# A change to a kernel

A Trainium2 kernel in raw Bass. Each change is traced through the code before it is run; then its result is given, and at the end why.

## The inputs

From the reference program:

~~~python
D_MODEL = 1024
BATCH = 1
SEQ = 512
DEPTH = 2
GRID_W = 64
CTX_LEN = 256
HEAD_DIM = 64
GROUP_W = D_MODEL // 4
A_HEADS = GROUP_W // HEAD_DIM
A_KV = A_HEADS // 2
B_HEADS = GROUP_W // HEAD_DIM
B_KV = B_HEADS // 2
F_CH = 64
F_GROUPS = GROUP_W // F_CH
R_HEADS = GROUP_W // HEAD_DIM
MIX_W = 4 * GROUP_W
Q_BLOCK = 128
WINDOW = 128
RET_CHUNK = 128
ROPE_THETA = 10000.0
FF_DIM = -(-8 * D_MODEL // (3 * 256)) * 256
ALPHA = (2.0 * DEPTH) ** 0.25
BETA = (8.0 * DEPTH) ** -0.25
NORM_EPS = 1e-6
NEG_INF = -1e30
F32 = jnp.float32
SPLITS = (A_HEADS * HEAD_DIM, A_KV * HEAD_DIM, A_KV * HEAD_DIM,
          B_HEADS * HEAD_DIM, B_KV * HEAD_DIM, B_KV * HEAD_DIM,
          F_GROUPS * F_CH,
          GROUP_W, GROUP_W, GROUP_W, GROUP_W)
SPLIT_IDX = tuple(int(i) for i in np.cumsum(SPLITS)[:-1])
IN_W = sum(SPLITS)
kernel_name = 'hybrid_parallel_group_dit_block'
_drawn_inputs = setup_inputs
def setup_inputs(seed: int = 0) -> dict:
    key = jax.random.key(seed)
    ks = jax.random.split(key, 20)
    D = D_MODEL
    def nrm(k, shape, s):
        return jax.random.normal(k, shape, F32) * s
    gamma0 = 1.0 - 2.0 ** (-5.0 - jnp.arange(R_HEADS, dtype=F32))
    decay_logit = jnp.log(gamma0 / (1.0 - gamma0))
    return {
        'x': nrm(ks[0], (BATCH, SEQ, D), 1.0),
        'c': nrm(ks[1], (BATCH, D), 1.0),
        'ctx': nrm(ks[2], (BATCH, CTX_LEN, D), 1.0),
        'c_ctx': nrm(ks[3], (D,), 1.0),
        'w_mod': nrm(ks[4], (DEPTH, D, 6 * D), 0.5 * D ** -0.5),
        'b_mod': nrm(ks[5], (DEPTH, 6 * D), 0.02),
        'w_in': nrm(ks[6], (DEPTH, D, IN_W), D ** -0.5),
        'a_q_norm': 1.0 + nrm(ks[7], (DEPTH, HEAD_DIM), 0.02),
        'a_k_norm': 1.0 + nrm(ks[8], (DEPTH, HEAD_DIM), 0.02),
        'b_sink': nrm(ks[9], (DEPTH, B_HEADS), 0.5),
        'f_mix': nrm(ks[10], (DEPTH, F_GROUPS, F_CH, F_CH), F_CH ** -0.5),
        'r_decay': decay_logit[None, None, :] + nrm(ks[11], (DEPTH, 2, R_HEADS), 0.05),
        'r_gn_w': 1.0 + nrm(ks[12], (DEPTH, GROUP_W), 0.02),
        'w_out': nrm(ks[13], (DEPTH, MIX_W, D), BETA * MIX_W ** -0.5),
        'ln1_w': 1.0 + nrm(ks[14], (DEPTH, D), 0.02),
        'ln1_b': nrm(ks[15], (DEPTH, D), 0.02),
        'w_gate_up': nrm(ks[16], (DEPTH, D, 2 * FF_DIM), D ** -0.5),
        'w_down': nrm(ks[17], (DEPTH, FF_DIM, D), BETA * FF_DIM ** -0.5),
        'ln2_w': 1.0 + nrm(ks[18], (DEPTH, D), 0.02),
        'ln2_b': nrm(ks[19], (DEPTH, D), 0.02),
    }
def setup_inputs(seed=0):
    import zlib
    import numpy as np
    out = dict(_drawn_inputs(seed))
    spreads = {}
    factors = {'ctx': 3.921,
     'c_ctx': 2.954,
     'b_mod': 5.306,
     'a_q_norm': 33.922,
     'a_k_norm': 29.09,
     'b_sink': 25.64,
     'r_gn_w': 51.831}
    for name, (base, spread) in spreads.items():
        noise = np.random.default_rng([zlib.crc32(name.encode()), seed]).standard_normal(out[name].shape)
        drawn = base * np.exp(spread * noise) if base else spread * noise
        out[name] = __import__('jax').numpy.asarray(drawn.astype(out[name].dtype))
    for name, factor in factors.items():
        out[name] = (out[name] * factor).astype(out[name].dtype)
    return out
~~~

## The kernel

This version passes the check below. Parts that the changes do not touch are left out, as marked.

~~~python
from contextlib import ExitStack
import numpy as np
import concourse.bass as bass
from concourse import mybir
ALU = mybir.AluOpType
ACT = mybir.ActivationFunctionType
F32 = mybir.dt.float32
R32 = mybir.dt.float32r
AX = mybir.AxisListType.X
P = 128
D = 1024
DEPTH = 2
CTX, SEQ = 256, 512
TOK = CTX + SEQ
NT = TOK // P
CT = CTX // P
HD = 64
FF = 2816
FC = FF // P
HALF = FC // 2
# ... lines 21 to 43 left out
    for key in order:
# ... lines 45 to 61 left out
    for half, items in FFN_MODS.items():
# ... lines 63 to 70 left out
FFN_WHEN = ffn_plan()
# ... lines 72 to 103 left out
def build(nc, x, c, ctx_in, c_ctx, w_mod, b_mod, w_in, a_q_norm, a_k_norm, b_sink, f_mix, r_decay,
          r_gn_w, w_out, ln1_w, ln1_b, w_gate_up, w_down, ln2_w, ln2_b, out):
    tab = {k: nc.inline_tensor(v, name="tab_" + k)[tuple(slice(None) for _ in v.shape)] for k, v in tables().items()}
    stack = ExitStack()
    with stack:
# ... lines 109 to 116 left out
        X = place("resid", [P, NT, D])
# ... lines 118 to 120 left out
        LO_END = at[0]
        fill_acc = place("fill_acc", [P, 2, 512], offset=LO_END - 12288)
        dft_b = place("dft_b", [P, 2, 512], offset=LO_END - 8192)
# ... lines 124 to 127 left out
        PR = at[0]
        at[0] += 62720
        BR = at[0]
# ... lines 131 to 139 left out
        rope_grid = place("rope_grid", [P, 4, 2, HD], offset=PR + 60160)
        pre = place("pre", [P, NT, 512], offset=BR)
        tmp1 = place("tmp1", [P, 512], offset=BR + 12288)
        tmp2 = place("tmp2", [P, 512], offset=BR + 14336)
# ... lines 144 to 147 left out
        delta = place("delta", [P, 1152], offset=PR + 55296)
# ... lines 149 to 154 left out
        chan = place("chan", [P, 2, P], offset=LO_END - 2048)
        mix_bd = place("mix_bd", [P, 2, P], offset=LO_END - 1024)
# ... lines 157 to 162 left out
        silu_g = place("silu_g", [P, 2, TOK], offset=PR + 33792)
# ... lines 164 to 176 left out
        qk_w = place("qk_w", [P, 2, HD])
# ... lines 178 to 188 left out
        ssq = place("ssq", [P, NT, 6])
        rms = place("rms", [P, NT, 6])
        sink = place("sink", [P, 4])
# ... lines 192 to 197 left out
        sink_r = place("sink_r", [P, 8], R32)
        ones_r = sink_r[:, 4:5]
        sink_lo = place("sink_lo", [P, 8])
        row_pick = sink_lo[:, 4:6]
        silu_warm = place("silu_warm", [P, 1])
        gn_w = place("gn_w", [P, 2])
# ... lines 204 to 206 left out
        ps = stack.enter_context(nc.psum_tensor("ps", [P, 8, 512], F32))
        sems = {}
        def sem(*name):
            key = "_".join(str(n) for n in name)
            if key not in sems:
                sems[key] = stack.enter_context(nc.semaphore(key))
            return sems[key]
# ... lines 214 to 217 left out
        w_hi, w_ready, ring_used, mod_used = sem("w_hi"), sem("w_ready"), sem("ring_used"), sem("mod_used")
        col_out, col_read = sem("col_out"), sem("col_read")
        gate_summed, gate_row_ready, gate_out, gate_read = (sem("gate_summed"), sem("gate_row_ready"), sem("gate_out"),
                                                            sem("gate_read"))
# ... lines 222 to 226 left out
        def tiles_of(l):
            return ALL if l < DEPTH - 1 else LAT
        def block_tiles(l, b):
            return tiles_of(l) if b == 2 else ALL
        def token_parts(l):
            return [(0, 384), (384, 384)] if l < DEPTH - 1 else [(CTX, SEQ)]
        def kv_only(l, b, t):
            return l == DEPTH - 1 and b < 2 and t < CT
# ... lines 235 to 238 left out
        def unit_release_wait(e, u):
            _, n, slots, mods, _ = UNITS[u]
            if n:
                e.wait_ge(w_ready, slots)
# ... lines 243 to 254 left out
        GATE_NO = {(l, seg, i): 4 * l + 2 * s + i for l in range(DEPTH) for s, seg in enumerate(("modG", "modC")) for i in range(2)}
# ... lines 256 to 264 left out
        def acc_wait(e, l, seg, p, n, nt, last_slot):
            if n == nt - 1:
                e.wait_ge(ring_used, last_slot + 1)
            else:
                need(e, seg + "_acc", l, p * (nt - 1) + n + 1)
        def win_last_slot(l, b):
            return SLOT0[(l, "win")] + (8 * b + 7 if b < 4 else 35)
# ... lines 272 to 289 stand in the diff
                return hs_hi[:, s, :], hs_lo[:, s, :]
            s = ((p - 2) * HALF + j) % 8
            return act_hi[:, s, :], act_lo[:, s, :]
        def hid_slot_wait(e, l, p, j):
            n, depth = (p % 2) * HALF + j, 3 if p < 2 else 8
            if n >= depth:
                m = n - depth
                e.wait_ge(ring_used, dn_slot(l, p - p % 2 + m // HALF, m % HALF) + 1)
            elif p >= 2:
                e.wait_ge(ring_used, SLOT0[(l, "gu1")] + 4 * (HALF - 1) + n // 2 + 1)
# ... lines 300 to 332 left out
        def summed_wait(e, item):
            if item in COL_NO:
                e.wait_ge(col_out, COL_NO[item] + 1)
            else:
                e.wait_ge(gate_summed, GATE_NO[item] + 1)
# ... lines 338 to 340 left out
        def ffn_sum_chunk(half, n):
            last = max(f for f in range(HALF) for _, m, _, part in FFN_WHEN[half][f] if m == n and part == 3)
# ... lines 343 to 351 left out
        def wait_low(e, key, n):
            need(e, "low_ready", key, n + 1)
# ... lines 354 to 356 left out
        def signals(name, l):
            if isinstance(l, tuple):
                if name == "low_ready":
                    return 0 if l == (DEPTH - 1, 2) else len(tiles_of(l[0]))
                if name == "h_half":
                    return 0 if l == (DEPTH - 1, 2) else 2
                return len(tiles_of(l[0]))
            nt, blocks = len(tiles_of(l)), [len(block_tiles(l, b)) for b in range(4)]
            n_attn, n_ret, need_ctx = len(attn_pairs(l)), len(ret_items(l)), l < DEPTH - 1
# ... lines 366 to 372 stand in the diff
                "o_norm": n_attn, "o_hi": n_attn, "o_lo": n_attn, "sink_in": 16, "delta_in": 16, "mix_zero": 1, "mix_in": 80, "dft_in": 32,
                "g_done": 1, "g_ready": 1, "ab_done": nt, "ab_ready": nt, "four_done": 4 if need_ctx else 2,
                "four_hi": 4 if need_ctx else 2, "four_lo": 4 if need_ctx else 2, "gn_in": 48,
                "ret_a_ready": n_ret, "ret_b_ready": n_ret, "decayed_ready": 2 * n_ret, "ret_values": n_ret,
                "strip_arg": 4, "strip_exp": 12, "strip_ready": 4, "o_ret_ready": 2, "gn_centred": 2, "gn_x_read": 2,
                "gn_var": 2, "gn_sd_ready": 2, "y_ready": 2, "y_hi": 2, "y_lo": 2, "norm_in": 64, "silu_ready": 2 * HALF, "hid_ready": 2 * HALF,
                "hid_hi": 4 * HALF, "hid_split": 4 * HALF, "wout_read": 2 * nt, "dn_read": 4 * nt,
            }[name]
        def need(e, name, l, n):
            before = NORMS[:NORMS.index(l)] if isinstance(l, tuple) else range(l)
            e.wait_ge(sem(name), n + sum(signals(name, k) for k in before))
# ... lines 384 to 457 left out
        def _(pool):
# ... lines 459 to 471 left out
            for l, seg in ORDER:
                u0, g0 = UNIT0[(l, seg)], SLOT0[(l, seg)]
# ... lines 474 to 486 left out
        def _(pe):
# ... lines 488 to 547 left out
            def mod_gates(l, seg, bank):
                for i in range(2):
                    m, n = GATE_NO[(l, seg, i)], GATE_OUT[(l, seg, i)]
                    pe.wait_ge(gate_row_ready, m + 1)
                    pe.wait_ge(bias_row_in[m % 2], 16 * (m // 2 + 1))
                    for o in range(streams_of((l, seg, i))):
                        if n + o >= 2:
                            pe.wait_ge(gate_read, n + o - 1)
                        nc.tensor.matmul(ps[:, bank + (n + o) % 2, :], sel[:, o:o + 1].to_broadcast([3, P]), mod_row[:, m % 2, :],
                                         start=True, stop=True).then_inc(gate_out, 1)
            def transposes(key, n):
                need(pe, "xn_ready", key, n + 1)
                if n > 0:
                    need(pe, "h_ready", key, n)
                    if shared_modulation(key, n - 1):
                        nt = len(tiles_of(key[0]))
                        need(pe, "h_half", key, signals("h_half", key) - (nt - n))
                for k in range(KC):
                    mm = nc.tensor.transpose(ps[:, 6 + k // 4, (k % 4) * P:(k % 4 + 1) * P], xn[:, n % 2, k * P:(k + 1) * P],
                                             ident[:, :])
                mm.then_inc(sem("xn_T"), 1)
            def project(l):
# ... lines 570 to 582 left out
                if l > 0:
                    for n, t in enumerate(ALL):
                        wait_low(pe, key, n)
                        for j in range(8):
                            pe.wait_ge(w_ready, g + j + 1)
                            s, w = slice(t * P, (t + 1) * P), slice(256 if kv_only(l, 0, t) else 0, 512)
                            mm = product(ps[:, t, w], act_hi[:, j, s], act_lo[:, j, s],
                                         ring_hi[:, (g + j) % RING, w], ring_lo[:, (g + j) % RING, w], j == 0, j == KC - 1)
                            if n == NT - 1:
# ... lines 592 to 599 stand in the diff
                    for j in range(8):
                        pe.wait_ge(w_ready, g + 1)
                        for n, t in enumerate(tiles):
# ... lines 603 to 615 left out
                            if n == len(tiles) - 1:
                                mm.then_inc(ring_used, 1)
# ... lines 618 to 626 left out
                        late = 1 if b == 3 else 2
                        if b > 0 and late <= j < late + len(block_tiles(l, b - 1)):
                            tpose(b - 1, j - late, block_tiles(l, b - 1)[j - late])
                for j in range(4):
                    pe.wait_ge(w_ready, g + 1)
# ... lines 632 to 646 left out
            def attention(l):
# ... lines 648 to 653 left out
                def scores(i):
# ... lines 655 to 669 left out
                    last = [None, None]
# ... lines 671 to 793 left out
            def retention(l):
                items = ret_items(l)
                per = len(items) // 2
                half = [slice(0, HD), slice(HD, P)]
# ... lines 798 to 858 left out
            def last_pass(l, key, tiles, seg, p, g, m, left, ready):
                nt = len(tiles)
                for n, t in enumerate(tiles):
# ... lines 862 to 864 left out
                    for j in range(8):
                        if n == 0:
                            pe.wait_ge(w_ready, g + j + 1)
# ... lines 868 to 872 left out
                        if n == nt - 1:
                            mm.then_inc(ring_used, 1)
# ... lines 875 to 878 left out
            def gate_up(l, fh):
                lo_col, width, parts = (0, 384, 2) if l < DEPTH - 1 else (CTX, 512, 1)
                seg = f"gu{fh}"
                g0 = SLOT0[(l, seg)]
                f0 = fh * HALF
                def chunk(g, f):
# ... lines 885 to 887 left out
                        need(pe, "dn_read", l, 2 * len(tiles_of(l)))
# ... lines 889 to 892 left out
                    for j in range(4):
                        pe.wait_ge(w_ready, g + j + 1)
                        for q in range(2):
                            k = 2 * j + q
                            for gu in range(2):
# ... lines 898 to 935 stand in the diff
                    chunk(g0 + 4 * f, f)
            def down(l, fh):
                tiles = tiles_of(l)
                nt = len(tiles)
                seg_slot = [dn_slot(l, p, 0) for p in range(4)]
                def sums():
                    for n, item in enumerate(FFN_MODS[(l, fh)]):
                        if item in GATE_NO:
                            pe.wait_ge(ffn_mod_used, ffn_units_to((l, fh), n))
                            gate_sums(item, mod_acc_ffn[:, ffn_acc((l, fh), n), :, :], 6 + item[2])
                def piece(p, j, t):
                    g = seg_slot[p] + j
                    a_hi, a_lo = hid_slot(p, j)
                    s = slice(t * P, (t + 1) * P)
                    return product(ps[:, t, :], a_hi[:, s], a_lo[:, s], ring_hi[:, g % RING, :], ring_lo[:, g % RING, :],
                                   j == 0, j == HALF - 1)
                def arrived(p, j):
                    pe.wait_ge(w_ready, seg_slot[p] + j + 1)
                    need(pe, "hid_split", l, p * HALF + j + 1)
                for dh in range(2):
                    p = 2 * fh + dh
# ... lines 957 to 976 stand in the diff
                            for j in range(by_tile):
                                if n == 0:
                                    arrived(p, j)
                                mm = piece(p, j, t)
                                if n == nt - 1:
# ... lines 982 to 987 stand in the diff
                            mm = piece(p, j, t)
                            if n == nt - 1:
                                mm.then_inc(ring_used, 1)
# ... lines 991 to 1016 left out
                need(pe, "qk_read", l, sum(len(block_tiles(l, b)) for b in range(4)))
# ... lines 1018 to 1026 left out
        def _(act):
# ... lines 1028 to 1034 left out
            def mod_gates(l, seg, bank):
                for i, b in enumerate(MOD_BLOCKS[seg]):
                    n = GATE_OUT[(l, seg, i)]
                    for o in range(streams_of((l, seg, i))):
                        act.wait_ge(gate_out, n + o + 1)
                        a.activation(bc[:, o, (b % 2) * 512:(b % 2 + 1) * 512], ps[:, bank + (n + o) % 2, :],
                                     ACT.Copy).then_inc(gate_read, 1)
            def norm_steps(key, tiles):
                last = key == (DEPTH - 1, 2)
# ... lines 1044 to 1080 left out
            def project(l):
                tp = [0]
                def read_T(b, n, t):
# ... lines 1084 to 1098 left out
                    ins.then_inc(sem("qk_read"), 1)
                    tp[0] += 1
                for b in range(4):
                    if 0 < b < 4:
                        if b == 1:
                            for n, t in enumerate(ALL):
                                need(act, "ssq_ready", l, n + 1)
                                h0 = 4 if kv_only(l, 0, t) else 0
                                a.activation(rms[:, t, h0:], ssq[:, t, h0:], ACT.Sqrt, bias=eps[:, :], scale=1.0 / HD).then_inc(sem("rms_sd"), 1)
# ... lines 1108 to 1110 left out
                    for n, t in enumerate(tiles):
                        if n == len(tiles) - 1:
                            act.wait_ge(ring_used, win_last_slot(l, b) + 1)
# ... lines 1114 to 1118 left out
                        if b < 2:
                            a.activation(v_attn["AB"[b]][:, t, :], acc[:, 384:512], ACT.Copy)
                            w = slice(256 if kv_only(l, b, t) else 0, 384)
                            ins = a.activation(pre[:, t, w], acc[:, w], ACT.Copy)
                        elif b == 2:
                            ins = a.activation(pre[:, t, :], acc, ACT.Copy)
                        else:
# ... lines 1126 to 1131 stand in the diff
                        a.activation(silu_warm[:, :], eps[:, :], ACT.Silu)
                act.wait_ge(ring_used, win_last_slot(l, 4) + 1)
                for r, (c0, width) in enumerate(token_parts(l)):
                    for c in range(2):
                        a.activation(gate_ret[:, c, c0:c0 + width], ps[:, 2 * c + r, 0:width], ACT.Silu).then_inc(sem("gate_silu"), 1)
            def attention(l):
# ... lines 1138 to 1172 left out
                def out_hi(i):
                    g, t, b, _ = pairs[i]
# ... lines 1175 to 1189 stand in the diff
                    if 1 <= s < total + 1:
                        read_T(s - 1, 0)
# ... lines 1192 to 1203 left out
            def fourier(l):
# ... lines 1205 to 1210 left out
                for n, t in enumerate(tiles):
                    need(act, "ab_done", l, n + 1)
                    a.activation(four_ab[:, t, :], ps[:, n % 4, :], ACT.Copy,
                                 scale=1.0 if t >= CT else (SEQ / CTX) ** 0.5).then_inc(sem("ab_ready"), 1)
                need(act, "o_hi", l, len(attn_pairs(l)))
                need(act, "o_lo", l, len(attn_pairs(l)))
                act.dma_start(centre[:, :, :], tab["centre"]).then_inc(sem("gn_in"), 16)
                act.wait_ge(sem("lg_set"), 1)
                need(act, "delta_in", l, 16)
                for h in range(4):
                    c, e = divmod(h, 2)
                    a.activation(strip_ctx[c][:, e, :], delta[:, 512:1152], ACT.Exp, scale=lg[:, l, 0, h:h + 1]).then_inc(sem("strip_exp"), 1)
# ... lines 1223 to 1229 left out
                for n in range(4 if need_ctx else 2):
                    ch = n % 2
                    if need_ctx and n < 2:
                        a.activation(act_hi[:, 4 + ch, 0:CTX], ps[:, 5, ch * 256:(ch + 1) * 256], ACT.Copy).then_inc(sem("four_hi"), 1)
                    else:
                        a.activation(act_hi[:, 4 + ch, CTX:TOK], ps[:, 6 + ch, :], ACT.Copy).then_inc(sem("four_hi"), 1)
            def group_norm(l):
                items = ret_items(l)
                live = slice(0 if l < DEPTH - 1 else CTX, TOK)
                def parts(c):
# ... lines 1240 to 1245 left out
                def squares(c):
# ... lines 1247 to 1262 left out
                squares(0)
                deviations(0)
                out_copy(1)
# ... lines 1266 to 1272 stand in the diff
            def hid_high(l, p, j):
                cols = slice(0 if l < DEPTH - 1 else CTX, TOK)
                need(act, "hid_ready", l, p // 2 * HALF + j + 1)
                hid_slot_wait(act, l, p, j)
                a.activation(hid_slot(p, j)[0][:, cols], hid[:, j, cols], ACT.Copy).then_inc(sem("hid_hi"), 1)
            def gate_half(l, fh):
                width, parts = (384, 2) if l < DEPTH - 1 else (512, 1)
                lo_col = 0 if l < DEPTH - 1 else CTX
                g0 = SLOT0[(l, f"gu{fh}")]
                def chunk(f, done, free):
                    e = f % 2
# ... lines 1284 to 1291 stand in the diff
                    for n, (_, u, _, (ml, seg, i), part) in enumerate(units):
                        if (units[n - 2][0] if n >= 2 else -1) != done:
# ... lines 1294 to 1299 left out
                if fh == 1:
                    act.wait_ge(ring_used, g0)
# ... lines 1302 to 1319 left out
            act.dma_start(ident[:, :], tab["ident"]).then_inc(ident_in, 16)
# ... lines 1321 to 1323 left out
            act.dma_start(X[:, 0:CT, :], ctx_in[0].rearrange("(t p) d -> p t d", p=P)).then_inc(x_in[2], 16)
# ... lines 1325 to 1376 left out
            act.wait_ge(sem("start_raw_a"), NT)
            act.wait_ge(sem("start_raw_d"), NT)
# ... lines 1379 to 1381 left out
            start_row_read(2, 6)
            start_row_read(3, 7)
# ... lines 1384 to 1408 stand in the diff
                for i in range(2):
                    gate_rows((l, "modC", i), 6 + i)
                down_hi(l, 0)
                gate_half(l, 1)
# ... lines 1413 to 1418 stand in the diff
        def _(dve):
            v = nc.vector
            step_no = [0]
            def link(ins):
                step_no[0] += 1
                ins.then_inc(sem("dve_step"), 1)
                dve.wait_ge(sem("dve_step"), step_no[0])
            raised = {}
            def done(ins, name):
                raised[name] = raised.get(name, 0) + 1
                ins.then_inc(sem(name), 1)
                dve.wait_ge(sem(name), raised[name])
            def low(dst, src, high):
                return v.tensor_tensor(dst, src, high.bitcast(F32), ALU.subtract)
            def residual(l, seg, p, n, t, nt, last_slot, half, fresh):
                acc_wait(dve, l, seg, p, n, nt, last_slot)
                if seg == "dn" and p + n == 0:
                    dve.wait_ge(gate_read, gates_done(l, "modC"))
# ... lines 1437 to 1439 left out
                if fresh:
                    ins = v.scalar_tensor_tensor(X[:, t, cols], X[:, t, cols], ALPHA, y, ALU.mult, ALU.add)
                else:
                    ins = v.tensor_tensor(X[:, t, cols], X[:, t, cols], y, ALU.add)
# ... lines 1444 to 1448 left out
            def norm_steps(key, tiles, first):
                last = key == (DEPTH - 1, 2)
# ... lines 1451 to 1470 left out
                for step in range(len(tiles) + 3):
                    if step <= len(tiles):
                        low_part(step - 3)
                    for s in (2, 1, 0):
# ... lines 1475 to 1484 left out
                        elif s == 1:
                            if first:
# ... lines 1487 to 1492 left out
                                ins = v.scalar_tensor_tensor(X[:, t, :], X[:, t, :], st[:, t, 15:16], bc[:, 3, :],
# ... lines 1494 to 1499 left out
                            link(half_stats(t, 17, 1))
                            variance(t, 17, "var2")
                        elif s == 2 and not last:
                            need(dve, "sd2", key, n + 1)
                            link(v.reciprocal(st[:, t, 32:33], st[:, t, 31:32]))
# ... lines 1505 to 1510 stand in the diff
                    return q[:, 0:256].rearrange("p (a b d) -> p a b d", a=2, b=2)
                def by_key_head(q):
                    return q[:, 0:256].rearrange("p (b a d) -> p a b d", a=2, b=2)
                def rotate(dst, src, heads, grid, t):
                    table = (rope_grid if grid else rope_seq)[:, t - CT, :, :]
                    s3 = src.rearrange("p (h d) -> p h d", d=HD)
                    axes, part = (2, 16) if grid else (1, 32)
                    n = heads * HD
                    pat = "p (h a s d) -> p h a s d"
# ... lines 1520 to 1523 left out
                    for s in range(2):
                        ins = v.tensor_tensor(t5[:, :, :, s, :], s5[:, :, :, 1 - s, :],
# ... lines 1526 to 1532 left out
                def arrange(b, n, t):
# ... lines 1534 to 1538 left out
                    if kv_only(l, b, t):
                        key = slice(256, 384)
                        if b == 0:
# ... lines 1542 to 1545 left out
                            ins = v.tensor_tensor(o[:, key].rearrange("p (h d) -> p h d", d=HD), tmp1[:, key].rearrange("p (h d) -> p h d", d=HD),
# ... lines 1547 to 1549 left out
                    elif b == 0:
# ... lines 1551 to 1558 left out
                        ins = v.tensor_tensor(dst[:, 256:384].rearrange("p (h d) -> p h d", d=HD),
# ... lines 1560 to 1574 left out
                        else:
                            ins = v.tensor_copy(o, src)
                    else:
# ... lines 1578 to 1599 stand in the diff
            def read_columns(item, bank, col):
                n = streams_of(item)
                dst, bias = col_slots(item)
                dve.wait_ge(col_out, COL_NO[item] + 1)
                done(v.tensor_tensor(dst, ps[:, bank, col:col + 4 * n].rearrange("p (k s) -> p k s", s=n), bias, ALU.add), "col_read")
# ... lines 1605 to 1608 left out
            def ffn_terms(half, f):
                for u, n, item, part in FFN_WHEN[half][f]:
                    acc = mod_acc_ffn[:, ffn_acc(half, n), :, :]
                    dve.wait_ge(ffn_mod_in[u % 2], 16 * (u // 2 + 1))
                    if part == 0:
                        for m in range(n):
                            if ffn_acc(half, m) == ffn_acc(half, n):
                                summed_wait(dve, FFN_MODS[half][m])
# ... lines 1617 to 1623 left out
            def attention(l):
                pairs = attn_pairs(l)
                total = len(pairs)
                def maximum(i, a):
# ... lines 1628 to 1632 left out
                    v.tensor_reduce(negmax[:, m:m + 1], flat[:, 0:n], AX, ALU.max, negate=True).then_inc(sem("neg_ready"), 1)
# ... lines 1634 to 1697 left out
            def retention(l):
# ... lines 1699 to 1701 left out
                def decays(i):
# ... lines 1703 to 1706 left out
                    for a in range(2):
# ... lines 1708 to 1713 left out
                        v.tensor_tensor(decayed[:, i % 2, a, 0:n], ps[:, 2 * (i % 2) + a, 0:n], d,
                                        ALU.mult).then_inc(sem("decayed_ready"), 1)
# ... lines 1716 to 1725 left out
                if l < DEPTH - 1:
                    dve.wait_ge(gate_summed, GATE_NO[(l, "modG", 1)] + 1)
# ... lines 1728 to 1737 left out
            def hid_lows(l, p, js):
                cols = slice(0 if l < DEPTH - 1 else CTX, TOK)
                for j in js:
                    hi_, lo_ = hid_slot(p, j)
                    need(dve, "hid_hi", l, p * HALF + j + 1)
                    done(low(lo_[:, cols], hid[:, j, cols], hi_[:, cols]), "hid_split")
            def up_half(l, fh):
# ... lines 1745 to 1754 stand in the diff
                            if item in COL_NO:
                                dve.wait_ge(col_out, COL_NO[item] + 1)
                        hid_lows(l, 2 * fh, range(4 if fh else 1))
                    need(dve, "silu_ready", l, fh * HALF + f + 1)
                    for n, item in enumerate(FFN_MODS[(l, fh)]):
# ... lines 1760 to 1817 left out
            for k in range(KC):
                if k % 4 == 0:
                    for n in (k // 2, k // 2 + 1):
                        read_columns((0, "modA", START_BLOCKS[n]), (0, 1, 6, 7)[n], 0)
                dve.wait_ge(sem("start_hi"), k + 1)
# ... lines 1823 to 1828 stand in the diff
                project(l)
                attention(l)
                strips(l)
                retention(l)
                dve.wait_ge(gate_read, gates_done(l, "modG"))
                last = SLOT0[(l, "wout")] + 7
# ... lines 1835 to 1837 left out
                def first_1(n, t):
                    residual(l, "wout", 1, n, t, nt, last + 8, 1, True)
                    need(dve, "wout_read", l, nt + n + 1)
                def first_2(n, t):
                    residual(l, "dn", 3, n, t, nt, dn_slot(l, 3, HALF - 1), 1, False)
# ... lines 1843 to 1854 stand in the diff
_OUTS = [((1, SEQ, D), "float32")]
def kernel(**inputs):
# ... lines 1857 to 1873 left out
~~~

## The check

Each version is built for the chip and then run in the instruction-level simulator with its race detector on. The run must end, and the outputs must be finite and agree with the reference within bounds. A version can fail by a data race, a semaphore race, a deadlock, NaN or inf, wrong values, a read of memory that it has not written, or a refusal by the build. The simulator fills memory that was never written with NaN and refuses most reads of bytes that still belong to an earlier tile. The race detector takes semaphore waits and drains, with what follows from them, as order. Queue order serves between TensorE's matmuls and transposes, except in the row-tile case below; on another engine it does not order a compute instruction's write after an earlier compute instruction's read, whatever the distance. It also counts as data races, when nothing orders them, two engines on one PSUM bank and 32-partition quadrant, reads included; two matmuls from different row tiles of one tiling mode into one bank and quadrant; and two Pool instructions in which different Q7 cores both read or both write the same 16 partitions, the cores being counted from each operand's start partition. A wait on an engine's compute instruction covers its earlier compute instructions. Most reads of SBUF or PSUM bytes last written under another tensor's name are refused, padding included.

## Change 1, to the kernel above

~~~diff
--- before.py
+++ after.py
@@ -272,18 +272,20 @@
         def dn_slot(l, p, j):
             return SLOT0[(l, f"dn{p // 2}")] + (p % 2) * HALF + j
         def gate_banks(l, fh, f):
-            parts, e = len(token_parts(l)), f % 2
-            if fh:
-                return (slice(2, 2 + parts), slice(4, 4 + parts)) if e else (slice(6, 6 + parts), slice(0, parts))
-            if (fh, f) == (0, 1):
-                return slice(4, 3 + 2 * parts, 2), slice(5, 4 + 2 * parts, 2)
-            return slice(4 * e, 4 * e + parts), slice(4 * e + 2, 4 * e + 2 + parts)
+            parts = len(token_parts(l))
+            if f % 2:
+                return slice(2, 2 + parts), slice(4, 4 + parts)
+            return slice(6, 6 + parts), slice(0, parts)
+        def gate_acc(l, fh, f, gu):
+            if fh == 0 and f < 2:
+                n_parts = len(tiles_of(l)) // 2
+                return ps[:, f * n_parts:(f + 1) * n_parts, gu * 256:gu * 256 + 256]
+            return ps[:, gate_banks(l, fh, f)[gu], 0:384 if l < DEPTH - 1 else 512]
         def sum_bank(l, fh, f):
             return gate_banks(l, fh, f)[1].stop - 1
-        def half_place(l, f, gu, r):
-            if l < DEPTH - 1:
-                return ps[:, 4 + gu + 2 * r if f else 2 * gu + r, 0:384], slice(r * 384, (r + 1) * 384)
-            return ps[:, 4 + gu if f else 2 * gu, r * 256:(r + 1) * 256], slice(CTX + r * 256, CTX + (r + 1) * 256)
+        def part_place(l, f, gu, r):
+            c0 = r * 256 + (0 if l < DEPTH - 1 else CTX)
+            return ps[:, r + f * len(tiles_of(l)) // 2, gu * 256:gu * 256 + 256], slice(c0, c0 + 256)
         def hid_slot(p, j):
             if p < 2:
                 s = (p * HALF + j) % 3
@@ -366,7 +368,7 @@
             return {
                 "win_acc": sum(blocks) - 4, "gate_silu": 2 * len(token_parts(l)), "wout_acc": 2 * (nt - 1), "dn_acc": 4 * (nt - 1),
                 "pre_ready": sum(blocks), "post_ready": sum(blocks), "qk_T": sum(blocks),
-                "qk_read": sum(blocks), "ssq_ready": NT, "rms_sd": NT, "qkw_in": 32 if l == 0 else 48, "qkw_set": 1, "sink_set": 1,
+                "qk_read": sum(blocks), "ssq_ready": NT, "squares": NT, "rms_sd": NT, "qkw_in": 32 if l == 0 else 48, "qkw_set": 1, "sink_set": 1,
                 "scores_a_ready": n_attn, "scores_b_ready": n_attn, "neg_ready": 2 * n_attn, "probs_ready": 2 * n_attn,
                 "probs_T_done": chunks_to(l, n_attn), "probs_T_act": chunks_to(l, n_attn, (0, 2)),
                 "probs_T_dve": chunks_to(l, n_attn, (1,)), "den_ready": n_attn, "values_done": n_attn, "o_raw_ready": n_attn,
@@ -592,8 +594,8 @@
                                 mm.then_inc(ring_used, 1)
                             elif j == KC - 1:
                                 mm.then_inc(sem("win_acc"), 1)
-                        if 1 <= n < NT - 2:
-                            transposes(key, n + 2)
+                            if (n, j) in ((0, 4), (0, 7), (2, 4)):
+                                transposes(key, {(0, 4): 3, (0, 7): 4, (2, 4): 5}[n, j])
                     g += 8
                 for b in range(1 if l else 0, 4):
                     tiles = block_tiles(l, b)
@@ -898,38 +900,39 @@
                                 w = slice(q * 256 + gu * P, q * 256 + (gu + 1) * P)
                                 wh, wl = ring_hi[:, (g + j) % RING, w], ring_lo[:, (g + j) % RING, w]
                                 for r in range(parts):
+                                    bank = gate_banks(l, fh, f)[gu].start + r
                                     if f == 0 and k == 0 and gu and l < DEPTH - 1:
-                                        need(pe, "dn_read", l, len(tiles_of(l)) + r + 1)
-                                    o = ps[:, gate_banks(l, fh, f)[gu].start + r, 0:width]
+                                        need(pe, "dn_read", l, len(tiles_of(l)) + bank + 1)
+                                    o = ps[:, bank, 0:width]
                                     s = slice(lo_col + r * width, lo_col + (r + 1) * width)
                                     mm = product(o, wh, wl, act_hi[:, k, s], act_lo[:, k, s], k == 0, k == 7)
                         mm.then_inc(ring_used, 1)
-                def half(f, r):
-                    for j in range(4):
-                        g = g0 + 4 * f + j
-                        pe.wait_ge(w_ready, g + 1)
-                        for q in range(2):
-                            k = 2 * j + q
-                            for gu in range(2):
-                                w = slice(q * 256 + gu * P, q * 256 + (gu + 1) * P)
-                                o, s = half_place(l, f, gu, r)
+                def part(f, r, last):
+                    for gu in range(2):
+                        o, s = part_place(l, f, gu, r)
+                        for j in range(4):
+                            g = g0 + 4 * f + j
+                            pe.wait_ge(w_ready, g + 1)
+                            for k in (2 * j, 2 * j + 1):
+                                w = slice(k % 2 * 256 + gu * P, k % 2 * 256 + (gu + 1) * P)
                                 mm = product(o, ring_hi[:, g % RING, w], ring_lo[:, g % RING, w], act_hi[:, k, s], act_lo[:, k, s],
                                              k == 0, k == 7)
-                        if r:
-                            mm.then_inc(ring_used, 1)
+                            if last and gu:
+                                mm.then_inc(ring_used, 1)
                 if fh == 0:
                     key, nt = (l, 1), len(tiles_of(l))
-                    for n in range(nt - 3, nt // 2 + 1):
+                    n_parts = nt // 2
+                    for n in ([1, 2] if n_parts == 2 else []):
                         transposes(key, n)
-                    for f in range(2):
-                        wait_low(pe, key, nt // 2 - 1)
-                        need(pe, "wout_read", l, 2 * nt if f else nt + nt // 2)
-                        half(f, 0)
-                        if nt // 2 + 1 + f < nt:
-                            transposes(key, nt // 2 + 1 + f)
-                    wait_low(pe, key, nt - 1)
-                    for f in range(2):
-                        half(f, 1)
+                    rest = list(range(3, nt))
+                    steps = [(f, r) for r in range(n_parts) for f in range(2)]
+                    for f, r in steps:
+                        if f == 0:
+                            wait_low(pe, key, 2 * r + 1)
+                            need(pe, "wout_read", l, nt + min(nt, r + n_parts + 1))
+                        part(f, r, r == n_parts - 1)
+                        if rest:
+                            transposes(key, rest.pop(0))
                 else:
                     pe.wait_ge(gate_read, gates_done(l, "modC"))
                 for f in range(0 if fh else 2, HALF):
@@ -957,20 +960,19 @@
                     by_tile = 0 if dh == 0 else 3 if fh else 2
                     if dh == 0:
                         need(pe, "hid_ready", l, fh * HALF + HALF - 1)
-                        if fh == 0:
-                            sums()
-                            need(pe, "hid_ready", l, HALF)
                         arrived(p, 0)
+                        late = [t for t in tiles if t in (0, 1)] if l < DEPTH - 1 else []
                         for t in tiles:
-                            if t >= CT:
+                            if t not in late:
                                 mm = piece(p, 0, t)
-                        if fh and l < DEPTH - 1:
-                            need(pe, "hid_ready", l, 2 * HALF)
-                            sums()
-                        for t in tiles:
-                            if t < CT:
-                                mm = piece(p, 0, t)
-                        mm.then_inc(ring_used, 1)
+                        if not late:
+                            mm.then_inc(ring_used, 1)
+                        need(pe, "hid_ready", l, (fh + 1) * HALF)
+                        sums()
+                        for t in late:
+                            mm = piece(p, 0, t)
+                        if late:
+                            mm.then_inc(ring_used, 1)
                     else:
                         for n, t in enumerate(tiles):
                             need(pe, "dn_read", l, (p - 1) * nt + n + 1)
@@ -982,6 +984,7 @@
                                     mm.then_inc(ring_used, 1)
                     for j in range(max(by_tile, 1), 3 if p == 3 else HALF):
                         if p == 0 and j == 2:
+                            pe.wait_ge(gate_row_ready, GATE_NO[(l, "modC", 1)] + 1)
                             mod_gates(l, "modC", 6)
                         arrived(p, j)
                         for n, t in enumerate(tiles):
@@ -1126,6 +1129,13 @@
                             a.activation(v_ret[:, t, :], acc[:, 256:512], ACT.Copy)
                             ins = a.activation(pre[:, t, 0:256], acc[:, 0:256], ACT.Copy)
                         ins.then_inc(sem("pre_ready"), 1)
+                    if b == 0:
+                        for n, t in enumerate(tiles):
+                            if n >= 2:
+                                need(act, "ssq_ready", l, n - 1)
+                            need(act, "pre_ready", l, n + 1)
+                            w = slice(256 if kv_only(l, b, t) else 0, 384)
+                            a.activation((tmp1, tmp2)[n % 2][:, w], pre[:, t, w], ACT.Square).then_inc(sem("squares"), 1)
                 for n, t in enumerate(block_tiles(l, 3)):
                     read_T(3, n, t)
                     if n == 2:
@@ -1175,15 +1185,22 @@
                     need(act, "o_norm", l, i + 1)
                     a.activation(act_hi[:, 2 * "AB".index(g) + b, t * P:(t + 1) * P], o_nrm[:, i % 2, :],
                                  ACT.Copy).then_inc(sem("o_hi"), 1)
-                act.dma_start(chan[:, :, :], tab["chan"]).then_inc(sem("mix_in"), 16)
-                act.dma_start(dft_b[:, :, :], tab["dft"][:, 3, :, :]).then_inc(sem("dft_in"), 16)
-                need(act, "mix_zero", l, 1)
-                for g in range(4):
-                    r = slice((g % 2) * HD, (g % 2) * HD + HD)
-                    act.dma_start(mix_bd[r, g // 2, r], f_mix[l, g]).then_inc(sem("mix_in"), 16)
-                for c in range(2):
-                    act.dma_start(gn_w[:, c:c + 1], r_gn_w[l, c * P:(c + 1) * P].rearrange("(p o) -> p o", o=1)).then_inc(sem("gn_in"), 16)
+                def loads(s):
+                    if s == 4:
+                        act.dma_start(chan[:, :, :], tab["chan"]).then_inc(sem("mix_in"), 16)
+                        act.dma_start(dft_b[:, :, :], tab["dft"][:, 3, :, :]).then_inc(sem("dft_in"), 16)
+                        need(act, "mix_zero", l, 1)
+                    if 5 <= s < 9:
+                        g = s - 5
+                        r = slice((g % 2) * HD, (g % 2) * HD + HD)
+                        act.dma_start(mix_bd[r, g // 2, r], f_mix[l, g]).then_inc(sem("mix_in"), 16)
+                    if 9 <= s < 11:
+                        c = s - 9
+                        act.dma_start(gn_w[:, c:c + 1], r_gn_w[l, c * P:(c + 1) * P].rearrange("(p o) -> p o", o=1)).then_inc(sem("gn_in"), 16)
+                    if s == 11:
+                        act.dma_start(delta[:, :], tab["delta"]).then_inc(sem("delta_in"), 16)
                 for s in range(total + 3):
+                    loads(s)
                     if s == total // 2 + 4:
                         need(act, "values_done", l, total // 2)
                         act.dma_start(dft_a[:, :, :, :], tab["dft"][:, 0:3, :, :]).then_inc(sem("dft_in"), 16)
@@ -1266,7 +1283,14 @@
                 out_hi(0)
                 squares(1)
                 deviations(1)
+                mod_gates(l, "modG", 6)
                 out_hi(1)
+            def load_layer(l):
+                act.dma_start(qk_w[:, 0, :], a_q_norm[l].partition_broadcast(P)).then_inc(sem("qkw_in"), 16)
+                act.dma_start(qk_w[:, 1, :], a_k_norm[l].partition_broadcast(P)).then_inc(sem("qkw_in"), 16)
+                if l > 0:
+                    act.dma_start(rope_grid[:, :, :, :], tab["rope_grid"]).then_inc(sem("qkw_in"), 16)
+                act.dma_start(sink[:, :], b_sink[l].partition_broadcast(P)).then_inc(sem("sink_in"), 16)
             def load_norm(l, w, b):
                 act.dma_start(bc[:, 2, :], w[l].partition_broadcast(P)).then_inc(sem("norm_in"), 16)
                 act.dma_start(bc[:, 3, :], b[l].partition_broadcast(P)).then_inc(sem("norm_in"), 16)
@@ -1284,8 +1308,8 @@
                     act.wait_ge(ring_used, done)
                     if free is not None:
                         need(act, "hid_ready", l, free)
-                    ins = a.activation(silu_g[:, e, lo_col:TOK].rearrange("p (r n) -> p r n", r=parts),
-                                       ps[:, gate_banks(l, fh, f)[0], 0:width], ACT.Silu)
+                    ins = a.activation(silu_g[:, e, lo_col:TOK].rearrange("p (r n) -> p r n", r=parts if fh or f > 1 else len(tiles_of(l)) // 2),
+                                       gate_acc(l, fh, f, 0), ACT.Silu)
                     ins.then_inc(sem("silu_ready"), 1)
                 units = [(f, *unit) for f in range(HALF) for unit in FFN_WHEN[(l, fh)][f]]
                 def load_mods(done):
@@ -1384,25 +1408,19 @@
             act.wait_ge(col_read, 4)
             for k in range(4, KC):
                 modulate(k)
+            load_layer(0)
             for l in range(DEPTH):
                 tiles = tiles_of(l)
                 nt = len(tiles)
-                act.dma_start(qk_w[:, 0, :], a_q_norm[l].partition_broadcast(P)).then_inc(sem("qkw_in"), 16)
-                act.dma_start(qk_w[:, 1, :], a_k_norm[l].partition_broadcast(P)).then_inc(sem("qkw_in"), 16)
-                if l > 0:
-                    act.dma_start(rope_grid[:, :, :, :], tab["rope_grid"]).then_inc(sem("qkw_in"), 16)
-                act.dma_start(sink[:, :], b_sink[l].partition_broadcast(P)).then_inc(sem("sink_in"), 16)
                 project(l)
                 need(act, "sink_in", l, 16)
                 need(act, "post_ready", l, pre_count(l, 3, NT - 1))
                 need(act, "qk_T", l, sum(len(block_tiles(l, b)) for b in range(4)))
-                act.dma_start(delta[:, :], tab["delta"]).then_inc(sem("delta_in"), 16)
                 attention(l)
                 fourier(l)
                 group_norm(l)
                 need(act, "y_lo", l, 2)
                 load_norm(l, ln1_w, ln1_b)
-                mod_gates(l, "modG", 6)
                 norm_steps((l, 1), tiles)
                 load_norm(l, ln2_w, ln2_b)
                 gate_half(l, 0)
@@ -1413,6 +1431,7 @@
                 if l < DEPTH - 1:
                     for i in range(2):
                         gate_rows((l + 1, "modG", i), 6 + i)
+                    load_layer(l + 1)
                 down_hi(l, 1)
                 norm_steps((l, 2), tiles)
         @block.vector
@@ -1505,6 +1524,15 @@
                             done(v.scalar_tensor_tensor(st[:, t, 33:34], st[:, t, 29:30], -1.0, st[:, t, 32:33],
                                                         ALU.mult, ALU.mult), "scale2")
                     modulate_half(step - 2)
+            def prepare(l):
+                need(dve, "qkw_in", l, 32 if l == 0 else 48)
+                done(v.tensor_scalar_mul(qk_w[:, 1, :], qk_w[:, 1, :], 0.125), "qkw_set")
+                need(dve, "sink_in", l, 16)
+                link(v.tensor_copy(sink_r[:, 0:4], sink[:, :]))
+                link(low(sink_lo[:, 0:4], sink[:, :], sink_r[:, 0:4]))
+                link(v.tensor_scalar_mul(sink_r[:, 0:4], sink_r[:, 0:4].bitcast(F32), row_pick[:, 0:1]))
+                done(v.scalar_tensor_tensor(sink_r[:, 0:4], sink_lo[:, 0:4], row_pick[:, 1:2], sink_r[:, 0:4].bitcast(F32),
+                                            ALU.mult, ALU.add), "sink_set")
             def project(l):
                 tp = [0]
                 def by_head(q):
@@ -1578,22 +1606,13 @@
                         ins = rotate(o[:, 0:256], src[:, 0:256], 4, False, t) if lat else v.tensor_copy(o[:, 0:256], src[:, 0:256])
                     done(ins, "post_ready")
                     tp[0] += 1
-                need(dve, "qkw_in", l, 32 if l == 0 else 48)
-                done(v.tensor_scalar_mul(qk_w[:, 1, :], qk_w[:, 1, :], 0.125), "qkw_set")
-                need(dve, "sink_in", l, 16)
-                link(v.tensor_copy(sink_r[:, 0:4], sink[:, :]))
-                link(low(sink_lo[:, 0:4], sink[:, :], sink_r[:, 0:4]))
-                link(v.tensor_scalar_mul(sink_r[:, 0:4], sink_r[:, 0:4].bitcast(F32), row_pick[:, 0:1]))
-                done(v.scalar_tensor_tensor(sink_r[:, 0:4], sink_lo[:, 0:4], row_pick[:, 1:2], sink_r[:, 0:4].bitcast(F32),
-                                            ALU.mult, ALU.add), "sink_set")
                 for b in range(4):
                     tiles = block_tiles(l, b)
                     if b == 0:
                         for n, t in enumerate(tiles):
-                            need(dve, "pre_ready", l, n + 1)
+                            need(dve, "squares", l, n + 1)
                             w, h0 = slice(256 if kv_only(l, b, t) else 0, 384), 4 if kv_only(l, b, t) else 0
-                            link(v.tensor_tensor(tmp2[:, w], pre[:, t, w], pre[:, t, w], ALU.mult))
-                            done(v.reduce_sum(ssq[:, t, h0:], tmp2[:, w].rearrange("p (h d) -> p h d", d=HD), AX), "ssq_ready")
+                            done(v.reduce_sum(ssq[:, t, h0:], (tmp1, tmp2)[n % 2][:, w].rearrange("p (h d) -> p h d", d=HD), AX), "ssq_ready")
                     for n, t in enumerate(tiles):
                         need(dve, "pre_ready", l, pre_count(l, b, n))
                         arrange(b, n, t)
@@ -1745,10 +1764,10 @@
                 width, parts = (384, 2) if l < DEPTH - 1 else (512, 1)
                 lo_col = 0 if l < DEPTH - 1 else CTX
                 def chunk(j):
-                    e, pat = j % 2, dict(r=parts)
+                    e, pat = j % 2, dict(r=parts if fh or j > 1 else len(tiles_of(l)) // 2)
                     done(v.tensor_tensor(hid[:, j, lo_col:TOK].rearrange("p (r n) -> p r n", **pat),
                                     silu_g[:, e, lo_col:TOK].rearrange("p (r n) -> p r n", **pat),
-                                    ps[:, gate_banks(l, fh, j)[1], 0:width], ALU.mult), "hid_ready")
+                                    gate_acc(l, fh, j, 1), ALU.mult), "hid_ready")
                 for f in range(HALF):
                     if f == HALF - 1:
                         for item in FFN_MODS[(l, fh)]:
@@ -1823,6 +1842,7 @@
                 done(low(act_lo[:, k, :], xnT[:, k, :], act_hi[:, k, :]), "start_lo")
             dve.wait_ge(const_in, 16 * N_CONST)
             done(v.tensor_copy(mask_r[:, :, :], mask[:, :, :]), "mask_set")
+            prepare(0)
             for l in range(DEPTH):
                 tiles = tiles_of(l)
                 nt = len(tiles)
@@ -1843,12 +1863,14 @@
                     need(dve, "dn_read", l, 3 * nt + n + 1)
                 norm_steps((l, 1), tiles, first_1)
                 up_half(l, 0)
-                dve.wait_ge(gate_row_ready, GATE_NO[(l, "modC", 1)] + 1)
+                dve.wait_ge(gate_summed, GATE_NO[(l, "modC", 1)] + 1)
                 down_low(l, 0)
                 up_half(l, 1)
                 if l < DEPTH - 1:
-                    dve.wait_ge(gate_row_ready, GATE_NO[(l + 1, "modG", 1)] + 1)
+                    dve.wait_ge(gate_summed, GATE_NO[(l + 1, "modG", 1)] + 1)
                 down_low(l, 1)
+                if l < DEPTH - 1:
+                    prepare(l + 1)
                 norm_steps((l, 2), tiles, first_2)
 _INS = ["x", "c", "ctx", "c_ctx", "w_mod", "b_mod", "w_in", "a_q_norm", "a_k_norm", "b_sink", "f_mix", "r_decay",
         "r_gn_w", "w_out", "ln1_w", "ln1_b", "w_gate_up", "w_down", "ln2_w", "ln2_b"]
~~~

### Trace

1. Hunks in order.
 - `gate_banks`, `gate_acc`, `part_place`: FFN PSUM banks; chunks 0 and 1 of fh=0 now pack gate and up in one bank.
 - `signals`: adds `"squares": NT`.
 - PE `project`: transposes 3, 4, 5 move into tile loops n=0 and n=2.
 - PE `gate_up`: `half` becomes `part`, with new `wait_low` and `wout_read` counts.
 - PE `down`: tiles 0 and 1 go late, `sums()` comes after full `hid_ready`; a `gate_row_ready` wait precedes `mod_gates`.
 - ACT `project`: Square into `tmp1`/`tmp2`.
 - ACT `attention`: loads spread over steps; `delta` moved in.
 - ACT `group_norm`: modG gates before `out_hi(1)`; `load_layer` is new.
 - ACT `gate_half`, DVE `up_half`: reads through `gate_acc`.
 - ACT main: `load_layer(l + 1)` before `down_hi(l, 1)`.
 - DVE: `prepare`, reduction from `tmp1`/`tmp2`, waits on `gate_summed`.

2. Packed banks, l=0: nt=6, n_parts=3. `part_place` gives bank r for f=0 and r+3 for f=1, gate columns 0:256 and up columns 256:512. Does the up group's start flag destroy the gate sums? The `gu` loop is outermost, so the gate runs k=0..7 before up starts. The Trainium skill's PSUM page says `first_mm` clears bits, not data, so closed gate sums survive. For l=1, n_parts=2: banks 0,1 and 2,3, and c0 = 256+256r. `gate_acc` reads the same banks; 768/3 and 512/2 are both 256, matching the rearranges. DVE has one PSUM input. Closed.

3. Increments in `part`: `if last and gu` sits in the j loop beside the k loop, so each f gives four `ring_used`, f=0 before f=1. The last steps for l=0 are (0,2), (1,2). The value g0+4 therefore means banks 0..2 are complete, including up. ACT may read them while PE writes bank 5: different banks. Eight slots stay held, as with the old two halves.

4. Do wout reads precede the overwrites? For l=0 the wait at f=0 is nt+4, nt+5, nt+6 at r=0,1,2. Tile n has bank n, so r=0 frees 0..3 (0 and 3 needed), r=1 frees 4, r=2 frees 5. For l=1, tiles 2..5: nt+3 frees banks 2..4 (0 and 2 needed), nt+4 frees bank 5 as well (1 and 3 needed). The bank-per-tile reading agrees with the removed waits. Closed.

5. Can these waits cycle? The removed `range(nt - 3, nt // 2 + 1)` began at transpose 3 for l=0, and at 1 for l=1, so 0..2 and 0 are issued earlier. The DVE loop handles low parts at step-3 and modulation at step-2. l=0 r=0 needs low tile 1 (step 4) and wout tile 3 (step 3); transposes 0..2 suffice. T(3) follows (0,0), T(4) follows (1,0). (0,1) needs low tile 3, whose transpose is done. T(5) follows (0,1); (0,2) needs low tile 5. For l=1, T(1), T(2) precede, T(3) follows (0,0), and (0,1) needs low tile 3. No cycle.

6. Later chunks: f=2 uses banks 6,7 and 0,1; f=3 uses 2,3 and 4,5. Bank 3 held chunk 1's gate and up, so a silu-only wait would be too weak for f=3. The waits at the head of `chunk` are left out. The gate and up are both begun at k=0, and the loop itself has no split wait beyond f==0, so what sits at the head has to serve both; a `hid_ready` count would cover both readers. Nothing printed shows a race. Banks 6,7 follow `wait_low` of the last tile, which needs both transposed halves consumed. For fh=1, f=0 the up bank equals r, so `bank + 1` equals the old `r + 1`.

7. PE `project`: after tile 0, j=4, T(3) needs `xn_ready` 4, reached at step 5 with T(2) done. T(4) at j=7 needs step 6, whose predecessor modulates tile 3, already transposed. T(5) at n=2, j=4 precedes `wait_low` 3. Bank 0's group stays open, but the transposes write banks 6,7, and bits clear per bank. Closed.

8. `down`, dh=0: `hid_ready` of HALF-1 leaves chunk 10 pending, an even chunk on banks 6,7,0,1 (l=0) or 6,0 (l=1). Early pieces write banks 2..5, last used by chunk 9 or earlier. Late tiles 0,1 and `sums()` on 6,7 wait for all HALF. `arrived(p, 0)` needs `hid_split` of slice 0, which DVE makes at f==HALF-1 before its last chunk. One `ring_used` is raised on either branch. At l=1, fh=1 `sums()` is newly called; `FFN_MODS[(l, fh)]` is already indexed there in `up_half`, so the key exists.

9. DVE now waits for `gate_summed`, not `gate_row_ready`. Could PE overwrite bank 7 while ACT reads row sums? `mod_gates` for i=0 may use both banks, but the new wait on `GATE_NO[(l, "modC", 1)] + 1` precedes it. For modG of layer l+1, the next users of 6,7 are the (l,2) transposes behind `xn_ready`; the ACT norm steps that feed the statistics follow `gate_rows` in ACT's stream. Closed. DVE waits for sums only after its own last `hid_ready`, so no cycle.

10. Squares: ACT waits `pre_ready` n+1 on its own copy, writes `tmp1`/`tmp2` by n%2, and waits `ssq_ready` n-1 from n=2. Trip 2 waits for 1, trip 5 for 4: exactly the read of the same buffer. DVE reduces after `squares` n+1. The context tiles of layer 1 use 256:384 on both sides, so no unwritten bytes are read. `arrange` writes tmp buffers after all six sums. ACT rewriting `pre` for block 1 needs block 0's `arrange`, which follows the squares; that wait is in left-out lines, but DVE's former read needed it equally. At layer 1, ACT's block 0 wait on `ring_used` follows PE's `wait_low` 5, hence the DVE norm.

11. `load_layer(1)`: qk_w and sink were last read long before, with `hid_ready` and the norms between. DVE `prepare(1)` waits 48 cumulative past 32, then sink 16 past 16. Its write of `sink_r` follows layer 0's PE attention through the FFN. `rope_grid` covers PR+60160..62208; silu_g ends at PR+39936 and delta at PR+59904. Other PR tenants during the FFN are not shown, so an overwrite is not demonstrated.

12. Attention loads: steps 4..11 exist for both layers, since total+3 exceeds 11 wherever the dft step total//2+4 and four tiles of four pairs are run. `mix_in` remains 16+64=80, `gn_in` 48, `dft_in` 32. `mix_zero` was previously awaited before any ACT attention work, so it cannot depend on that work. `delta` is loaded later than before and still awaited in `fourier`.

13. modG gates before `out_hi(1)`: would PE hold `gate_out` behind `y_hi` 2? That would hang. PE's modG call site is left out; no printed line puts it after `y_hi`. DVE's `gate_read` wait comes after `retention`, so DVE does not close a cycle. As `bc`, the slices 0 and 1 written have earlier readers in the previous layer's residuals only.

14. Nothing printed yields a fault. The riskiest new access is the packed bank pair in `part`, closed by the gu-outer loop, the f-wise `ring_used` and the `wout_read` counts. Remaining doubt lies in the unseen PE gate position, the head waits of `chunk` and PR tenancy. The forecast is a pass.

Verdict before the run: it passes the check (chance of passing: 74 in 100).

### Result

The version passed the check. It also gave the right result on a Trainium2 chip.

## Why change 1 passed

A near version failed with a data race:

~~~text
PsumBankConflict: PSUM bank conflict (core 0): PE WRITE(ps) and the earlier Activation READ(ps) both use PSUM bank 7, partitions 0-31, and nothing orders them: the earlier instruction is Activation instruction #462 and engine PE is only synchronized with Activation instructions through #461.
Prior Instruction I-12600 : ACT Activation wait:S[gate_summed]>=4 out=[dt.float32@mod_row_105_set+512:[[1024, 2], [1, 512]]] in=[dt.float32@ps_set+3584:[[4096, 2], [1, 512]], 0, 1, 0] func=ActivationFunctionType.Copy  update:S[gate_row_ready]++1
[cut]
~~~

From that version to this one:

~~~diff
--- before.py
+++ after.py
@@ -985,4 +985,5 @@
                     for j in range(max(by_tile, 1), 3 if p == 3 else HALF):
                         if p == 0 and j == 2:
+                            pe.wait_ge(gate_row_ready, GATE_NO[(l, "modC", 1)] + 1)
                             mod_gates(l, "modC", 6)
                         arrived(p, j)
~~~

The place most easily broken is bank 7 around the `modC` gates. The change moves DVE's wait from `gate_row_ready` to `gate_summed`. `down_low` can then release `hid_split` for the next slice before ACT has copied the summed rows out of PSUM. Formerly that DVE wait also ordered PE, through `arrived`.

Inside `mod_gates` the only wait on row copies for i=0 is `gate_row_ready` of its own gate, yet its outputs go to `ps[:, bank + (n + o) % 2, :]`. With two streams that takes both bank 6 and bank 7. The line `pe.wait_ge(gate_row_ready, GATE_NO[(l, "modC", 1)] + 1)` makes PE wait for both row copies first.

The near version lacks only that line. Its message names an ACT Copy waiting `gate_summed>=4`, reading `ps_set+3584` (7 × 512, bank 7), writing row slot 1 of `mod_row` and raising `gate_row_ready`. `GATE_NO` for `(0, "modC", 1)` is 3, so this is that gate's read. PE was synchronized only through #461. The PE write is not named, but it must be an i=0 matmul of `mod_gates` that lands in bank 7: the i=1 matmuls already wait for `gate_row_ready` 4, and the added wait could not order a write issued before it.

The deciding rule, in the message and on the skill's PSUM page: two engines may not use one bank and quadrant unordered. The near version was not run on a chip.

The trace in hindsight. Step 9 decided it: it asked whether PE could overwrite bank 7 while ACT reads row sums, and closed that with the added `gate_row_ready` wait. The near version's message bears this out.

Step 6 rested on the left-out waits at the head of `chunk`, step 10 partly on a left-out wait before `pre` is rewritten, step 11 on unseen tenants of PR, and step 13 on the unseen PE call site of the `modG` gates. The passing check settles these for this program: neither a race nor a hang arises there. The version also gave the right result on a chip.

Step 14 ranks the packed banks as riskiest; the near run places the demonstrated risk in step 9.

To carry over. When a wait on one engine is weakened from "rows copied out" to "sums written", check which other engine was ordered through it, and check every bank that engine's next writes rotate over, not only the bank of the item it waits for.
